# A change to a kernel

A Trainium2 kernel in Tile for eight cores. Each change is traced through the code before it is run; then its result is given, and at the end why.

## The inputs

From the reference program:

~~~python
D_MODEL = 1024
BATCH = 1
SEQ = 1024
DEPTH = 1
CHUNK = 64
N_MEM = 256
GDN_HEAD_DIM = 128
GDN_WIDTH = D_MODEL
GDN_HEADS = GDN_WIDTH // GDN_HEAD_DIM
CONV_WIDTH = 4
GLA_HEADS = 4
GLA_KEY_WIDTH = D_MODEL // 2
GLA_VAL_WIDTH = D_MODEL
GLA_KEY_DIM = GLA_KEY_WIDTH // GLA_HEADS
GLA_VAL_DIM = GLA_VAL_WIDTH // GLA_HEADS
GLA_GATE_RANK = 16
GLA_GATE_TAU = 16.0
XATTN_HEADS = 4
XATTN_HEAD_DIM = D_MODEL // XATTN_HEADS
D_FF = 4 * D_MODEL
NORM_EPS = 1e-6
IN_SIZES = (GDN_WIDTH, GDN_WIDTH, GDN_WIDTH, GDN_WIDTH, GDN_HEADS, GDN_HEADS,
            GLA_KEY_WIDTH, GLA_KEY_WIDTH, GLA_VAL_WIDTH, GLA_VAL_WIDTH, GLA_GATE_RANK,
            D_MODEL, D_MODEL)
IN_WIDTH = 4 * GDN_WIDTH + 2 * GDN_HEADS + 2 * GLA_KEY_WIDTH + 2 * GLA_VAL_WIDTH + GLA_GATE_RANK + 2 * D_MODEL
kernel_name = "hybrid_gdn_gla_gated_merge_xattn_sqrelu"
_drawn_inputs = setup_float32
def setup_float32(seed: int = 0) -> dict:
    key = jax.random.key(0)
    ks = iter(jax.random.split(key, 32))
    nrm = lambda shape, scale: jax.random.normal(next(ks), shape, jnp.float32) * scale
    gain = lambda n: 1.0 + nrm((DEPTH, n), 0.02)
    a_log = jnp.log(jax.random.uniform(next(ks), (DEPTH, GDN_HEADS), jnp.float32, 1.0, 16.0))
    dt = jnp.exp(jax.random.uniform(next(ks), (DEPTH, GDN_HEADS), jnp.float32, np.log(1e-3), np.log(1e-1)))
    dt_bias = dt + jnp.log(-jnp.expm1(-dt))
    return {
        "x": nrm((BATCH, SEQ, D_MODEL), 1.0),
        "mem": nrm((BATCH, N_MEM, D_MODEL), 1.0),
        "norm_mix_g": gain(D_MODEL),
        "w_in": nrm((DEPTH, D_MODEL, IN_WIDTH), D_MODEL ** -0.5),
        "gdn_conv_w": nrm((DEPTH, CONV_WIDTH, 3 * GDN_WIDTH), CONV_WIDTH ** -0.5),
        "gdn_a_log": a_log,
        "gdn_dt_bias": dt_bias,
        "gdn_norm_g": gain(GDN_HEAD_DIM),
        "gla_w_gate2": nrm((DEPTH, GLA_GATE_RANK, GLA_KEY_WIDTH), GLA_GATE_RANK ** -0.5),
        "gla_b_gate": nrm((DEPTH, GLA_KEY_WIDTH), 0.1),
        "gla_norm_g": gain(GLA_VAL_DIM),
        "w_branch_gdn": nrm((DEPTH, GDN_WIDTH, D_MODEL), GDN_WIDTH ** -0.5),
        "w_branch_gla": nrm((DEPTH, GLA_VAL_WIDTH, D_MODEL), GLA_VAL_WIDTH ** -0.5),
        "w_out": nrm((DEPTH, D_MODEL, D_MODEL), D_MODEL ** -0.5),
        "norm_xattn_g": gain(D_MODEL),
        "norm_mem_g": gain(D_MODEL),
        "xattn_wq": nrm((DEPTH, D_MODEL, D_MODEL), D_MODEL ** -0.5),
        "xattn_wk": nrm((DEPTH, D_MODEL, D_MODEL), D_MODEL ** -0.5),
        "xattn_wv": nrm((DEPTH, D_MODEL, D_MODEL), D_MODEL ** -0.5),
        "xattn_wo": nrm((DEPTH, D_MODEL, D_MODEL), D_MODEL ** -0.5),
        "norm_mlp_g": gain(D_MODEL),
        "mlp_w1": nrm((DEPTH, D_MODEL, D_FF), D_MODEL ** -0.5),
        "mlp_w2": nrm((DEPTH, D_FF, D_MODEL), D_FF ** -0.5),
        "norm_final_g": 1.0 + nrm((D_MODEL,), 0.02),
    }
def setup_float32(seed=0):
    import zlib
    import numpy as np
    out = dict(_drawn_inputs(seed))
    spreads = {}
    factors = {'norm_mix_g': 3.325,
     'gdn_norm_g': 8.0,
     'gla_b_gate': 3.995,
     'gla_norm_g': 8.0,
     'norm_xattn_g': 8.0,
     'norm_mem_g': 8.0,
     'norm_mlp_g': 14.066,
     'norm_final_g': 8.426}
    for name, (base, spread) in spreads.items():
        noise = np.random.default_rng([zlib.crc32(name.encode()), seed]).standard_normal(out[name].shape)
        drawn = base * np.exp(spread * noise) if base else spread * noise
        out[name] = __import__('jax').numpy.asarray(drawn.astype(out[name].dtype))
    for name, factor in factors.items():
        out[name] = (out[name] * factor).astype(out[name].dtype)
    return out
def setup_inputs():
    return {k: jnp.asarray(v).astype(jnp.bfloat16) for k, v in setup_float32(0).items()}
~~~

## The kernel

This version passes the check below. Parts that the changes do not touch are left out, as marked.

~~~python
import numpy as np
from concourse import mybir
import concourse.bass as bass
from concourse.libnrt import PhysicalAddress, get_dma_mask_from_physical, logical_to_physical_core_id
BF = mybir.dt.bfloat16
HF = mybir.dt.float16
F32 = mybir.dt.float32
A = mybir.ActivationFunctionType
O = mybir.AluOpType
AX = mybir.AxisListType
ALL = [list(range(8))]
EPS = 1e-6
P = 128
SET6 = "natural_log_exp_and_others"
def input_shard_spec():
    every = ("core_a", "core_b", "hbm")
    pair = ("core_a", "core_b")
    return {
        "x": (None, every, None),
        "mem": (None, every, None),
        "gdn_a_log": (None, every),
        "gdn_dt_bias": (None, every),
# ... lines 23 to 28 left out
def _consts():
    i = np.arange(P)
    ident = np.eye(P, dtype=np.float32)
    upper = (i[:, None] <= i[None, :]).astype(np.float32)
    neg = np.where(i[None, :] >= i[:, None], 0.0, -1e30).astype(np.float32)
    lvl = []
    for l in range(7):
        b = 1 << l
        m = (i[:, None] // (2 * b) == i[None, :] // (2 * b)) & ((i[:, None] // b) % 2 == 1) & ((i[None, :] // b) % 2 == 0)
        lvl.append(-m.T.astype(np.float32))
    gla = ((i[:, None] // 64 == i[None, :] // 64) & (i[None, :] >= i[:, None])).astype(np.float32)
    return np.concatenate([ident, upper, neg], 1), np.concatenate(lvl + [gla], 1).astype(np.float16)
def kernel(tc, ins, outs):
    nc = tc.nc
    out = outs[0]
    PS = bass.MemoryType.PSUM
# ... lines 45 to 47 left out
    id_d = nc.inline_tensor(np.eye(P, dtype=np.float16), name="consti")
    def bc(ap, n, axis=2):
        v = ap.unsqueeze(axis)
        s = list(v.shape)
        s[axis] = n
        return v.to_broadcast(s)
    def fl(ap):
        return ap.rearrange("p a b -> p (a b)")
    def gather(dst, src, stream):
        with tc.collective(replica_groups=ALL, shared_outs=[dst[:]], sems=1, stream=stream) as cc:
            (rs,) = cc.sems
            inc = cc.remote_dma_broadcast_einops(dst[:], src[:], remote_sem=rs, repeat="R p f -> S p R f")
            cc.wait_inc(rs, inc, acquire=[dst[:]])
# ... lines 61 to 76 left out
    def alltoall(dst, src, stream):
        with tc.collective(replica_groups=ALL, shared_outs=[dst[:]], sems=1, stream=stream) as cc:
            (rs,) = cc.sems
            inc = cc.remote_dma_broadcast_einops(dst[:], src[:], remote_sem=rs, rearrange="R p S f -> S p R f")
            cc.wait_inc(rs, inc, acquire=[dst[:]])
    with (
        tc.tile_pool(name="cst", bufs=1) as cst,
        tc.tile_pool(name="xch", bufs=1) as xch,
        tc.tile_pool(name="ring", bufs=8) as ring,
        tc.tile_pool(name="ps", bufs=8, space=PS) as psp,
    ):
        nc.scalar.preload_act_table_set(SET6)
        def bank(name, shape, dt=F32, tag="bank"):
            return psp.tile(shape, dt, name=name, tag=tag)
        rings = [ring]
        def ringt(name, shape):
            rings.append(rings.pop(0))
            return rings[-1].tile(shape, BF, name=name, tag="ring")
        def load_w(name, src, after=None):
            t = ringt(name, [P, 8, 512])
            if after is not None:
                nc.gpsimd.tensor_copy(t[0:1, 0, 0:1], after)
            v = src.rearrange("(k p) c -> p k c", p=P)
            for j in range(4):
                nc.sync.dma_start(out=t[:, 2 * j:2 * j + 2, :], in_=v[:, 2 * j:2 * j + 2, :])
            return t
        w_in = ins["w_in"][0]
        wv3 = lambda off, n: w_in[:, bass.ds(off, n)].rearrange("(k p) c -> p k c", p=P)
        xo = xch.tile([P, 1024], BF, name="xo", tag="arcv")
        nc.sync.dma_start(out=xo[:], in_=ins["x"][0])
        idb = cst.tile([P, P], HF, name="idb")
        nc.sync.dma_start(out=idb[:], in_=id_d[:])
        vraw = cst.tile([32, P], BF, name="vraw")
        for n, nm in enumerate(["norm_mix_g", "norm_mem_g", "norm_xattn_g", "norm_mlp_g"]):
            nc.sync.dma_start(vraw[8 * n:8 * n + 8, :], ins[nm][0].rearrange("(k p) -> k p", p=P))
        spid = nc.sync.partition_id()
        spid0 = nc.partition_id()
        xch_h = [xch.tile([P, 8, 512], HF, name=f"hTr{h}", tag=f"hTr{h}") for h in range(2)]
        mTr = xch.tile([P, 8, 256], HF, name="mTr", tag="brcv")
        kv_snd = xch.tile([P, 512], HF, name="kv_snd")
        a_snd = xch.tile([P, 8, P], HF, name="a_snd")
        b_snd = xch.tile([P, 8, 2 * P], BF, name="b_snd")
        eps = cst.tile([P, 1], F32, name="eps")
        nc.vector.memset(eps[:], EPS)
        ones = cst.tile([P, P], HF, name="ones")
        nc.vector.memset(ones[:], 1.0)
        onesb = cst.tile([P, P], BF, name="onesb")
        nc.vector.memset(onesb[:], 1.0)
        onesf = cst.tile([P, P], F32, name="onesf")
        nc.vector.memset(onesf[:], 1.0)
        tg = [cst.tile([P, 8, P], HF, name=f"tg{b}") for b in range(2)]
        xoT = cst.tile([P, 8, P], BF, name="xoT")
        vec = cst.tile([P, 48], F32, name="vec")
        cf = cst.tile([P, 384], F32, name="cf")
        cb = cst.tile([P, 8 * P], HF, name="cb")
        idf, upf, negf = cf[:, 0:128], cf[:, 128:256], cf[:, 256:384]
        glam = cb[:, 7 * P:8 * P]
        def rsqrt(dst, src, tmp, n, bias=None):
            nc.scalar.activation(tmp, src, A.Ln, bias=eps[0:dst.shape[0]], scale=1.0 / n)
            nc.scalar.activation(dst, tmp, A.Exp, scale=-0.5)
        with (
            tc.tile_pool(name="ph1", bufs=1) as p1,
            tc.tile_pool(name="win", bufs=1) as win,
            tc.tile_pool(name="tb", bufs=8) as tb,
            tc.tile_pool(name="tf", bufs=3) as tf,
        ):
            def t2(name, shape=(P, 1024), dt=HF):
                return tb.tile(list(shape), dt, name=name, tag="t2")
            def t4(name, shape=(P, 1024)):
                return tf.tile(list(shape), F32, name=name, tag="t4")
            w_vn = win.tile([P, 8, 146], BF, name="w_vn")
# ... lines 148 to 152 left out
            def load_slice(i, src):
                t = wsl[i // 4][:, i % 4]
                nc.sync.dma_start(out=t, in_=src)
                return t
            w_k = load_slice(0, wv3(spid * 128 + 1024, P))
            sx, lx, rx = (p1.tile([P, 1], F32, name=n) for n in ("sx", "lx", "rx"))
            junk = t2("junk", dt=BF)
            nc.scalar.activation(junk[:], xo[:], A.Square, accum_out=sx[:])
            rsqrt(rx[:], sx[:], lx[:], 1024)
            idbb = cst.tile([P, P], BF, name="idbb")
            nc.vector.tensor_copy(idbb[:], idb[:])
            xn = t2("xn")
            nc.vector.tensor_scalar(xn[:], xo[:], rx[:], None, O.mult)
            vps = bank("vps", [P, 32], BF)
# ... lines 167 to 170 left out
            hTo = [p1.tile([P, 512], HF, name=f"hTo{h}") for h in range(2)]
            for h in range(2):
                for k in range(4):
                    nc.tensor.transpose(pxt[h][:, k, :], xn[:, (4 * h + k) * P:(4 * h + k + 1) * P], idb)
                nc.vector.tensor_tensor(hTo[h][:].rearrange("p (k s) -> p k s", s=P), pxt[h][:],
                                        bc(g_mix[:, 4 * h:4 * h + 4], P), O.mult)
            gather(xch_h[0], hTo[0], "h0")
            gather(xch_h[1], hTo[1], "h1")
# ... lines 179 to 181 left out
            def behind(t):
                nc.gpsimd.tensor_copy(t, hTo[1][0:1, 0:1])
            behind(cf[0:1, 0:1])
            behind(cb[0:1, 0:1])
            mo = p1.tile([32, 1024], BF, name="mo", tag="zs")
# ... lines 187 to 194 left out
            w_z = win.tile([P, 8, P], BF, name="w_z")
# ... lines 196 to 199 left out
            wkv = [load_slice(6, wk_), load_slice(7, ins["xattn_wv"][0].rearrange("(k p) c -> p k c", p=P))]
            gpid = nc.gpsimd.partition_id()
            vr2 = p1.tile([15, P], BF, name="vr2")
            for sct in range(3):
                nc.gpsimd.dma_start(vr2[3 + 4 * sct:7 + 4 * sct, :],
                                    ins["gdn_conv_w"][0][:, bass.ds(gpid * 128 + sct * 1024, 128)])
            nc.gpsimd.dma_start(vr2[0:1, :], ins["gdn_norm_g"][:])
            nc.gpsimd.dma_start(vr2[1:2, :], ins["gla_norm_g"][:])
            nc.gpsimd.dma_start(vr2[2:3, :], ins["gla_b_gate"][:])
            sc2 = p1.tile([P, 2], BF, name="sc2")
            nc.gpsimd.dma_start(sc2[:, 0:1], ins["gdn_a_log"][0].partition_broadcast(P))
            nc.gpsimd.dma_start(sc2[:, 1:2], ins["gdn_dt_bias"][0].partition_broadcast(P))
            w2g = p1.tile([16, P], BF, name="w2g")
            nc.gpsimd.dma_start(w2g[:], ins["gla_w_gate2"][0])
            rst = p1.tile([P, 1024], BF, name="rst", tag="k2c")
            nc.gpsimd.memset(rst[:], 1.0)
            nc.gpsimd.memset(rst[:].rearrange("p (c s) -> p c s", s=64)[:, :, 0:1], 0.0)
            wg = [load_w(f"wg{i}", w_in[:, 7200 + 512 * i:7200 + 512 * i + 512]) for i in range(4)]
            wbl = [load_w(f"wbl{h}", ins["w_branch_gla"][0][:, 512 * h:512 * h + 512]) for h in range(2)]
            vn = p1.tile([P, 8, P], HF, name="vn")
            gab = p1.tile([P, 8, 18], F32, name="gab")
# ... lines 221 to 223 left out
            def nat(t, ks):
                for k in ks:
                    nc.tensor.matmul(nb[t // 3][:, t % 3, :], hTr(k, t, t + 1)[:, 0, :], w_vn[:, k, :],
                                     start=k == 0 and t % 3 == 0, stop=k == 7, skip_group_check=True)
            def pj(ps, w, h, ks=range(8)):
                for k in ks:
                    nc.tensor.matmul(ps[:], w[:, k, :], hTr(k, 4 * h, 4 * h + 4), start=k == 0, stop=k == 7, skip_group_check=True)
            def small(name):
                return p1.tile([P, 8], F32, name=name)
# ... lines 233 to 240 left out
            lgb = p1.tile([P, 8, 16], HF, name="lgb")
            nc.vector.tensor_copy(lgb[:], gab[:, :, 2:18])
            pj(kb[0], w_k, 0, range(4))
            lgT = p1.tile([16, 1024], HF, name="lgT")
# ... lines 245 to 257 left out
            KQs = p1.tile([P, 8, 2, P], HF, name="KQs", tag="KQs")
            v_s = p1.tile([P, 8, P], HF, name="v_s", tag="v_s")
            cpre = [t2(f"pre{i}") for i in range(3)]
            beta, e1, z, az, sp, g = small("beta"), small("e1"), small("z"), small("az"), small("sp"), small("g")
            ea = p1.tile([P, 1], F32, name="ea")
            dtb = p1.tile([P, 1], F32, name="dtb")
            nc.vector.tensor_copy(dtb[:], sc2[:, 1:2])
            nc.vector.tensor_scalar(z[:], gab[:, :, 0], dtb[:], None, O.add)
            gh2 = p1.tile([P, 2], F32, name="gh2")
            nc.vector.tensor_scalar(gh2[:], vec[:, 32:34], 0.5, None, O.mult)
            cdg = p1.tile([P, 3, 4, P], HF, name="cdg", tag="cdg")
# ... lines 269 to 296 left out
            MAGIC = float(0x5F3759DF)
            I32 = mybir.dt.int32
            def conv_pe(i, h):
                ps = bank(f"cv{i}{h}", [P, 512])
                for d in range(4):
                    b0 = max(512 * h, d)
                    nc.tensor.matmul(ps[:, b0 - 512 * h:512], cdg[:, i, d, :], cpre[i][:, b0 - d:512 * h + 512 - d],
                                     start=d == 0, stop=d == 3, skip_group_check=True)
                th = t2(f"th{i}{h}", (P, 512), F32)
                ins_ = nc.scalar.activation(th[:], ps[:], A.Tanh, scale=0.5)
                if i == 1 and h == 0:
                    tc.keep_in_program_order(ins_)
                return ps, th
            def conv_out(i, h, c):
                dst = v_s[:, 4 * h:4 * h + 4, :] if i == 2 else KQs[:, 4 * h:4 * h + 4, 1 - i, :]
                nc.vector.scalar_tensor_tensor(dst, c[1][:].rearrange("p (c s) -> p c s", s=P), 1.0,
                                               c[0][:].rearrange("p (c s) -> p c s", s=P), O.add, O.mult)
            def newton(dst, src, name, scale, bias, n=8, parts=P):
                a, y, t, u = (p1.tile([parts, n], F32, name=name + n_) for n_ in "aytu")
                nc.vector.tensor_scalar(a[:], src, scale, bias, O.mult, O.add)
                nc.vector.tensor_scalar(t[:].bitcast(I32), a[:].bitcast(I32), 1, None, O.logical_shift_right)
                nc.vector.tensor_scalar(y[:].bitcast(I32), t[:].bitcast(I32), -1.0, MAGIC, O.mult, O.add)
                for it in range(3):
                    nc.vector.tensor_tensor(t[:], y[:], y[:], O.mult)
                    nc.vector.scalar_tensor_tensor(u[:], t[:], -0.5, a[:], O.mult, O.mult)
                    nc.vector.scalar_tensor_tensor(dst if it == 2 else y[:], u[:], 1.5, y[:], O.add, O.mult)
            def square(col, name):
                sq = t2(name + "sq", (P, 8, P), BF)
                for h in range(2):
                    nc.scalar.activation(sq[:, 4 * h:4 * h + 4, :], KQs[:, 4 * h:4 * h + 4, col, :], A.Square)
                return sq
            def sumsq(sq, name):
                ps = bank(name + "ss", [P, 8])
                for c in range(8):
                    nc.tensor.matmul(ps[:, c:c + 1], sq[:, c, :], onesb[:, 0:1], start=True, stop=True)
                return ps
            done = set()
            zs = p1.tile([P, 1024], HF, name="zs", tag="zs")
            lrs = p1.tile([P, 1024], HF, name="lrs")
            lqk = p1.tile([P, 2, 1024], HF, name="lqk", tag="lqk")
            lqT, lkT = lqk[:, 0, :], lqk[:, 1, :]
            rk, br, rq, bh = small("rk"), small("br"), small("rq"), small("bh")
            decT = p1.tile([P, 8, P], HF, name="decT", tag="k2b")
            egc = p1.tile([P, 8, P], HF, name="egc", tag="egc")
            bdg = [p1.tile([P, 8, P], HF, name=f"bdg{i}", tag=f"bd{i}") for i in range(2)]
            KQ = p1.tile([P, 8, 2, P], HF, name="KQ", tag="k4")
            NA = p1.tile([P, 8, 3, P], HF, name="NA")
            RWs, qdecs = [], []
            def need(*names):
                while not done.issuperset(names):
                    yield 0.0
            def f_proj(w, name, evac):
                for h in range(2):
                    ps = bank(f"{name}{h}", [P, 512])
                    for k0 in (0, 4):
                        pj(ps, w, h, range(k0, k0 + 4))
                        yield 1.05
                    evac(h, ps)
                done.add(name)
            def ev_pre(i, eng):
                def ev(h, ps):
                    eng(cpre[i][:, h * 512:(h + 1) * 512], ps[:])
                return ev
            def ev_silu(dst, name):
                def ev(h, ps):
                    th = t2(f"{name}th{h}", (P, 512), F32)
                    nc.scalar.activation(th[:], ps[:], A.Tanh, scale=0.5)
                    nc.vector.scalar_tensor_tensor(dst[:, h * 512:(h + 1) * 512], th[:], 1.0, ps[:], O.add, O.mult)
                return ev
            def ev_lqk(i):
                def ev(h, ps):
                    sl = slice(h * 512, (h + 1) * 512)
                    if i:
                        nc.vector.tensor_copy(lqk[:, i, sl], ps[:])
                    else:
                        nc.scalar.activation(lqk[:, i, sl], ps[:], A.Copy, scale=float(128.0 ** -0.5))
                return ev
            gate_ps = {}
            def f_gates(which, name):
                for i in which:
                    ps = gate_ps[i] = bank(f"gate{i}", [P, 4, P])
                    for m in range(4):
                        for k in range(8):
                            nc.tensor.matmul(ps[:, m, :], wg[i][:, k, m * P:(m + 1) * P], hto(k), start=k == 0, stop=k == 7)
                        yield 0.53
                    if i >= 2:
                        gate_out(i)
                done.add(name)
            def gate_out(i):
                return nc.scalar.activation(tg[i // 2][:, 4 * (i % 2):4 * (i % 2) + 4, :], gate_ps[i][:], A.Tanh, scale=0.5)
            def f_q():
# ... lines 388 to 418 left out
                qdec = p1.tile([P, 8, P], HF, name="qdec", tag="bd1")
                qdecs.append(qdec)
                nc.vector.tensor_tensor(qdec[:], KQ[:, :, 1, :], egc[:], O.mult)
                done.add("qd")
            def f_v():
                RW = p1.tile([P, 8, 2, P], HF, name="RW", tag="RW2")
                RWs.append(RW)
                ps = bank("knat", [P, 8, P], HF)
                for c in range(8):
                    nc.tensor.transpose(ps[:, c, :], KQs[:, c, 0, :], idb)
                yield 0.5
                nc.vector.tensor_tensor(RW[:, :, 1, :], ps[:], bc(begc[:], P), O.mult)
                nc.vector.tensor_tensor(NA[:, :, 2, :], ps[:], bc(kds[:], P), O.mult)
                yield from need("v")
                c = []
# ... lines 434 to 440 left out
                for c in range(8):
                    nc.tensor.transpose(ps[:, c, :], v_s[:, c, :], idb)
                yield 0.5
                nc.vector.tensor_scalar(bh[:], beta[:], 0.5, None, O.mult)
                nc.vector.tensor_tensor(RW[:, :, 0, :], ps[:], bc(bh[:], P), O.mult)
                done.add("rw")
            TAU = 1.0 / 16.0
            bcum = p1.tile([P, 16, 64], F32, name="bcum")
            gel = p1.tile([P, 16], F32, name="gel")
            qt, kt = (p1.tile([P, 1024], BF, name=n) for n in ("qt", "kt"))
            qd, kd = (p1.tile([P, 1024], HF, name=n, tag=tg_) for n, tg_ in (("qd", "k2c"), ("kd", "kd")))
            brc = []
            def f_gla():
                tc.keep_in_program_order(nc.vector.tensor_tensor_scan(fl(bcum[:]), rst[:], fg[:], 0.0, O.mult, O.add))
                yield 0.0
                nc.scalar.activation(gel[:], bcum[:, :, 63], A.Exp, scale=TAU)
                d1 = t4("d1", (P, 16, 64))
                nc.gpsimd.tensor_tensor(d1[:], bcum[:], bc(bcum[:, :, 32], 64), O.subtract)
                d2 = t4("d2", (P, 16, 64))
                nc.gpsimd.tensor_tensor(d2[:], bc(bcum[:, :, 63], 64), bcum[:], O.subtract)
                yield from need("lq", "lk")
                for dst, src, d, sc, nm, fp32 in ((kd, lkT, d2, TAU, "e4x", False), (qt, lqT, d1, TAU, "e1x", True),
                                                  (kt, lkT, d1, -TAU, "e2x", True), (qd, lqT, bcum, TAU, "e3x", False)):
                    e = t4(nm) if fp32 else t2(nm)
                    nc.scalar.activation(e[:], fl(d[:]), A.Exp, scale=sc)
                    (nc.gpsimd if dst in (kd, kt) else nc.vector).tensor_tensor(dst[:], src, e[:], O.mult)
                    yield 0.0
                kdn = p1.tile([P, 8, P], HF, name="kdn", tag="cdg")
                SL = p1.tile([P, 16, P], BF, name="SL", tag="lqk")
                ps = bank("kdn", [P, 8, P], HF)
                for c in range(8):
                    nc.tensor.transpose(ps[:, c, :], kd[:, c * P:(c + 1) * P], idb)
                yield 0.5
                nc.scalar.copy(kdn[:], ps[:])
                yield 0.0
                for q in range(2):
# ... lines 477 to 483 left out
                    for c in range(8):
# ... lines 485 to 488 left out
                        elif n < 15:
                            nc.vector.scalar_tensor_tensor(SL[:, n + 1, :], SL[:, n, :], gel[:, n:n + 1], src, O.mult, O.add)
                        if c % 4 == 3:
                            yield 0.0
                yield from need("qd")
                aT = p1.tile([P, 8, P], HF, name="aT", tag="k2b")
                nc.gpsimd.memset(aT[:], 0.0)
                yield 0.0
                for h in range(2):
                    ps = bank(f"la{h}", [P, 4, P])
                    for c in range(4):
                        sl = slice((4 * h + c) * P, (4 * h + c + 1) * P)
                        nc.tensor.matmul(ps[:, c, :], kt[:, sl], qt[:, sl], start=True, stop=True)
                    yield 0.3
                    nc.vector.copy_predicated(aT[:, 4 * h:4 * h + 4, :], bc(glam.bitcast(mybir.dt.uint16), 4, 1), ps[:])
                yield 0.0
                yield from need("lr")
                for h in range(2):
                    sl = slice(h * 512, (h + 1) * 512)
                    ps = bank(f"lo{h}", [P, 4, 2, 64])
                    for c in range(4):
                        cc = 4 * h + c
                        nc.tensor.matmul(ps[:, c], vn[:, cc, :], aT[:, cc, :], start=True, stop=False, skip_group_check=True)
                        for j in range(2):
                            n = 2 * cc + j
                            if n > 0:
                                nc.tensor.matmul(ps[:, c, j, :], SL[:, n, :], qd[:, n * 64:(n + 1) * 64], start=False, stop=j == 1,
                                                 skip_group_check=True)
                    yield 0.7
                    po = ps[:].rearrange("p a b c -> p (a b c)")
                    sq = t2(f"lsq{h}", (P, 512), BF)
                    nc.scalar.activation(sq[:], po, A.Square)
                    nc.vector.scalar_tensor_tensor(b_snd[:, 4 * h:4 * h + 4, 0:P], ps[:].rearrange("p a b c -> p a (b c)"), gh2[:, 1:2],
                                                   lrs[:, sl].rearrange("p (a b) -> p a b", b=P), O.mult, O.mult)
                    yield 0.0
                    yield 0.0
                    p2 = bank(f"lss{h}", [P, 4, P])
                    nc.tensor.matmul(p2[:], onesb[:], sq[:], start=True, stop=True)
                    yield 0.3
                    nc.scalar.copy(b_snd[:, 4 * h:4 * h + 4, P:2 * P], p2[:])
                yield from need("kv")
                b_rcv = xch.tile([P, 8, 2 * P], BF, name="b_rcv", tag="brcv")
                brc.append(b_rcv)
                alltoall(b_rcv, b_snd, "gla")
                done.add("gla")
            def f_mem():
                sm_, rm_ = (p1.tile([32, 1], F32, name=n) for n in ("smm", "rmm"))
                junk = t2("junkm", (32, 1024), BF)
                nc.scalar.activation(junk[:], mo[:], A.Square, accum_out=sm_[:])
                yield 0.0
                newton(rm_[:], sm_[:], "nm", 1.0 / 1024, EPS, 1, 32)
                mn_ = t2("mn_", (32, 1024))
                nc.vector.tensor_scalar(mn_[:], mo[:], rm_[:], None, O.mult)
                yield 0.0
                ps = bank("mT", [P, 8, 32], HF)
                for k in range(8):
                    nc.tensor.transpose(ps[:, k, :], mn_[:, k * P:(k + 1) * P], idb[0:32, 0:32])
                yield 0.4
                mTo = p1.tile([P, 256], HF, name="mTo")
                nc.vector.tensor_tensor(mTo[:].rearrange("p (k s) -> p k s", s=32), ps[:], bc(g_mem, 32), O.mult)
                gather(mTr, mTo, "mem")
                done.add("mem")
                ps = bank("xoT", [P, 8, P], BF)
                for k in range(8):
# ... lines 553 to 555 left out
            def f_kv():
                mTk = tf.tile([P, 8, 256], HF, name="mTk", tag="t4")
                nc.gpsimd.tensor_copy(mTk[:].rearrange("p k (r s) -> p k r s", s=32), mTr[:].rearrange("p r (k s) -> p k r s", s=32))
                yield 1.0
                yield 1.0
# ... lines 561 to 565 left out
                for t in range(2):
                    for k in range(8):
                        nc.tensor.matmul(ps[:, 256 + t * P:256 + (t + 1) * P], mTk[:, k, t * P:(t + 1) * P], wkv[1][:, k, :],
                                         start=k == 0, stop=k == 7)
                        if k % 4 == 3:
                            yield 0.26
                nc.scalar.copy(kv_snd[:], ps[:])
                done.add("kv")
            import itertools
            bulk = itertools.chain(f_proj(w_q, "q", ev_pre(0, nc.scalar.copy)), f_proj(w_v, "v", ev_pre(2, nc.scalar.copy)),
                                   f_proj(w_lq, "lq", ev_lqk(0)), f_proj(w_lk, "lk", ev_lqk(1)),
                                   f_proj(w_lr, "lr", ev_silu(lrs, "lr")), f_kv(), f_gates((2, 3), "gates"),
# ... lines 578 to 580 left out
            gla = f_gla()
            def fill(us, nside=1):
                for gen in list(side):
                    for _ in range(2 if gen is gla else 1):
                        c = next(gen, None)
                        if c is None:
                            side.remove(gen)
                            break
                        us -= c
                while us > 0:
                    c = next(bulk, None)
                    if c is None:
                        c = next(late, None) if late_on else None
                        if c is None:
                            return
                    us -= c
            ck = [conv_pe(1, h) for h in range(2)]
            fill(0.5)
            for h in range(2):
                conv_out(1, h, ck[h])
# ... lines 601 to 603 left out
            nc.vector.tensor_copy(gc[:], gps[:])
            sq = square(0, "nk")
            fill(1.0)
            gcb = [bank(f"gcb{h}", [P, 4, P]) for h in range(2)]
            for h in range(2):
                nc.tensor.matmul(gcb[h][:], onesf[:], Ug[:, 4 * h:4 * h + 4, :], start=True, stop=True)
            kss = sumsq(sq, "nk")
            newton(rk[:], kss[:], "nk", 1.0, 4.0 * EPS)
            nc.vector.tensor_tensor(br[:], rk[:], beta[:], O.mult)
            brh = p1.tile([P, 8], HF, name="brh")
            nc.vector.tensor_copy(brh[:], br[:])
            nc.vector.tensor_tensor(bdg[0][:], bc(idb, 8, 1), bc(brh[:], P), O.mult)
            fill(1.6)
            gl = small("gl")
            diff = t4("diff", (P, 8, P))
# ... lines 619 to 627 left out
            for h in range(2):
                ps = bank(f"bbk{h}", [P, 4, P])
                nc.tensor.matmul(ps[:], ones[:], bdg[0][:, 4 * h:4 * h + 4, :], start=True, stop=True)
                bbk.append(ps)
            for h in range(2):
                nc.vector.tensor_tensor(KQ[:, 4 * h:4 * h + 4, 0, :], KQs[:, 4 * h:4 * h + 4, 0, :], bbk[h][:], O.mult)
            fill(1.0)
            ge, kds, begc = small("ge"), small("kds"), small("begc")
            nc.scalar.activation(ge[:], gl[:], A.Exp)
# ... lines 637 to 646 left out
            for h in range(2):
                for c in range(4):
                    cc = 4 * h + c
                    nc.vector.scalar_tensor_tensor(NA[:, cc, 0, :], nk[h][:, c, :], rk[:, cc:cc + 1], decT[:, cc, :], O.mult, O.mult)
            fill(1.0)
            nc.vector.tensor_tensor(kds[:], kds[:], rk[:], O.mult)
            nc.vector.tensor_tensor(begc[:], begc[:], br[:], O.mult)
            def maskN(l, h):
                Mt = p1.tile([P, 4, P], HF, name=f"M{l}{h}", tag=f"Mt{h}{l % 2}")
                nc.vector.tensor_tensor(Mt[:], NA[:, 4 * h:4 * h + 4, 0, :], bc(cb[:, l * P:(l + 1) * P], 4, 1), O.mult)
                return Mt
            Dp = [[bank(f"Dp{h}{w}", [P, 4, P]) for w in range(2)] for h in range(2)]
            Mts = [maskN(0, h) for h in range(2)]
            for h in range(2):
                nc.tensor.matmul(Dp[h][1][:], idb, bc(idb, 4, 1), start=True, stop=False, skip_group_check=True)
                nc.tensor.matmul(Dp[h][1][:], idb, Mts[h][:], start=False, stop=False, skip_group_check=True)
                nc.tensor.matmul(Dp[h][0][:], idb, bc(idb, 4, 1), start=True, stop=False, skip_group_check=True)
                for c in range(4):
                    nc.tensor.matmul(Dp[h][0][:, c, :], Mts[h][:, c, :], idb, start=False, stop=False, skip_group_check=True)
            def dcopy(l, h):
                new = []
                for w in range(2):
                    if w == 0 and l == 6:
                        new.append(None)
                        continue
                    t = p1.tile([P, 4, P], HF, name=f"D{l}{h}{w}", tag=f"D{h}{w}")
                    nc.scalar.copy(t[:], Dp[h][w][:])
                    new.append(t)
                return new
            Dh = [dcopy(0, h) for h in range(2)]
            Mts = [maskN(1, h) for h in range(2)]
            side += [f_mem(), gla, f_q(), f_v()]
            fill(1.0)
            for l in range(1, 7):
                Pms = []
                for h in range(2):
# ... lines 683 to 685 left out
                    Pm = p1.tile([P, 4, P], HF, name=f"Pm{l}{h}", tag=f"Pm{h}")
                    nc.vector.tensor_copy(Pm[:], psP[:])
                    Pms.append(Pm)
                if l < 6:
                    Mts = [maskN(l + 1, h) for h in range(2)]
                fill(1.6)
                for h in range(2):
                    DT = Dh[h][1]
# ... lines 694 to 698 left out
                    Dh[h] = dcopy(l, h)
                fill(1.6)
            while not done.issuperset(("rw", "qd")):
                fill(0.5)
            RW, qdec = RWs[0], qdecs[0]
            UW = p1.tile([P, 8, 2, P], HF, name="UW", tag="KQs")
            GT = p1.tile([P, 8, P], HF, name="GT", tag="v_s")
            W2n = p1.tile([P, 8, P], HF, name="W2n", tag="bd0")
            for c in range(0, 8, 2):
                ps = bank(f"uw{c}", [P, 2, 2, P])
                for j in range(2):
                    cc = c + j
                    nc.tensor.matmul(ps[:, j], Dh[cc // 4][1][:, cc % 4, :], RW[:, cc], start=True, stop=True)
                (nc.vector.tensor_copy if c % 4 else nc.scalar.copy)(UW[:, c:c + 2], ps[:])
            fill(1.0)
            for c in range(0, 8, 2):
                ps = bank(f"gm{c}", [P, 2, 2, P])
                for j in range(2):
                    cc = c + j
                    nc.tensor.matmul(ps[:, j], UW[:, cc, 1, :], NA[:, cc, 1:3, :], start=True, stop=True)
                nc.vector.tensor_tensor(GT[:, c:c + 2, :], qdec[:, c:c + 2, :], ps[:, :, 0, :], O.subtract)
                nc.scalar.activation(W2n[:, c:c + 2, :], ps[:, :, 1, :], A.Copy, scale=-1.0)
            late = iter(())
            while not done.issuperset(("gates", "lr", "z", "kv")):
                fill(1.0)
            yb = obn = None
            def onorm_a(h):
                ops = gops[h]
                sq = t2(f"osq{h}", (P, 512), BF)
                nc.scalar.activation(sq[:], fl(ops[:]), A.Square)
                t = t2(f"ozg{h}", (P, 512), F32)
                nc.vector.scalar_tensor_tensor(t[:], fl(ops[:]), gh2[:, 0:1], zs[:, h * 512:(h + 1) * 512], O.mult, O.mult)
                return sq, t
            def onorm_b(h, sq, t):
                p2 = bank(f"oss{h}", [P, 512])
                nc.tensor.matmul(p2[:], onesb[:], sq[:], start=True, stop=True)
                tmp = t2(f"oln{h}", (P, 512), F32)
                rb = t2(f"orb{h}", (P, 512), F32)
                rsqrt(rb[:], p2[:], tmp[:], 128.0)
                nc.vector.tensor_tensor(fl(a_snd[:])[:, h * 512:(h + 1) * 512], t[:], rb[:], O.mult)
            def gla_norm():
                nonlocal yb, obn
                yt = xch.tile([P, 2048], F32, name="ybt", tag="hTr1")
                ybt = [yt, brc[0]]
                yb = ybt[0][:, 0:1024].rearrange("p (k s) -> p k s", s=P)
                sst = ybt[0][:, 1024:1536].rearrange("p (k s) -> p k s", s=P)
                obn = ybt[0][:, 1536:2048].bitcast(HF).rearrange("p (k s) -> p k s", s=P)
                bss = ybt[1][:].rearrange("p (h j) f -> p h j f", j=2)
                nc.vector.tensor_tensor(sst, bss[:, :, 0, P:2 * P], bss[:, :, 1, P:2 * P], O.add)
                sln = t2("sln", (P, 4, P), F32)
                srb = t2("srb", (P, 4, P))
                rsqrt(srb[:], sst, sln[:], 256.0)
                nc.vector.tensor_tensor(obn.rearrange("p (h j) f -> p h j f", j=2), bss[:, :, :, 0:P], bc(srb[:], 2, 2), O.mult)
            kv_rcv = xch.tile([P, 8, 512], HF, name="kv_rcv", tag="hTr0")
            gather(kv_rcv, kv_snd, "kv")
            def f_yb():
                for hh in range(2):
                    ps = bank(f"yb{hh}", [P, 4, P])
                    for m in range(4):
                        for k in range(8):
                            nc.tensor.matmul(ps[:, m, :], wbl[hh][:, k, m * P:(m + 1) * P], obn[:, k, :], start=k == 0, stop=k == 7)
                        yield 0.53
                    nc.vector.scalar_tensor_tensor(yb[:, 4 * hh:4 * hh + 4, :], tg[1][:, 4 * hh:4 * hh + 4, :], 1.0, ps[:], O.add, O.mult)
            tc.keep_in_program_order(nc.scalar.preload_act_table_set(SET6))
            late_on = True
            early = "gla" in done
            late = f_gates((0, 1), "late")
            S = [None]
            gops = []
            for n in range(8):
                if n % 4 == 0:
                    ops = bank(f"go{n}", [P, 4, P])
                    gops.append(ops)
                if n < 7:
                    sps = bank(f"gs{n}", [P, P])
                    nc.tensor.matmul(sps[:], NA[:, n, 2, :], UW[:, n, 0, :], start=True, stop=n == 0)
                    if n > 0:
                        nc.tensor.matmul(sps[:], W2n[:, n, :], S[n][:], start=False, stop=True)
                    st = p1.tile([P, P], HF, name=f"S{n}", tag=f"S{n % 3}")
                    if n == 0:
                        nc.vector.tensor_copy(st[:], sps[:])
                    else:
                        nc.vector.scalar_tensor_tensor(st[:], S[n][:], ge[:, n:n + 1], sps[:], O.mult, O.add)
                    S.append(st)
                nc.tensor.matmul(ops[:, n % 4, :], UW[:, n, 0, :], NA[:, n, 1, :], start=True, stop=n == 0)
                if n > 0:
                    nc.tensor.matmul(ops[:, n % 4, :], S[n][:], GT[:, n, :], start=False, stop=True)
                fill(0.45)
                if n == 2 and early:
                    gla_norm()
                    late = itertools.chain(late, f_yb())
                if n == 4:
                    on0 = onorm_a(0)
                if n == 5:
                    onorm_b(0, *on0)
            on1 = onorm_a(1)
            fill(0.45)
            onorm_b(1, *on1)
            a_rcv = xch.tile([P, 8, P], HF, name="a_rcv", tag="arcv")
            alltoall(a_rcv, a_snd, "gdn")
            fill(100.0)
            if not early:
                while "gla" not in done:
                    fill(0.0)
                gla_norm()
                late = f_yb()
                fill(100.0)
            tc.keep_in_program_order(gate_out(0))
            tc.keep_in_program_order(gate_out(1))
            tc.keep_in_program_order(nc.scalar.preload_act_table_set(SET6))
            wbg = [load_w(f"wbg{h}", ins["w_branch_gdn"][0][:, 512 * h:512 * h + 512]) for h in range(2)]
            wo = [load_w(f"wo{h}", ins["w_out"][0][:, 512 * h:512 * h + 512]) for h in range(2)]
            wq = [load_w(f"wq{h}", ins["xattn_wq"][0][:, 512 * h:512 * h + 512]) for h in range(2)]
        with (
            tc.tile_pool(name="tail", bufs=1, reuse_waits="tile") as p2,
            tc.tile_pool(name="ring2", bufs=5, reuse_waits="tile") as ring2,
        ):
            def lin(w2, rhs, name, evac, mid=None):
                ps = [bank(f"{name}{hh}", [P, 4, P]) for hh in range(2)]
                for kh in range(2):
                    for hh in range(2):
                        for m in range(4):
                            for k in range(4 * kh, 4 * kh + 4):
                                nc.tensor.matmul(ps[hh][:, m, :], w2[hh][:, k, m * P:(m + 1) * P], rhs[:, k, :], start=k == 0 and m == 0, stop=k == 7,
                                                 skip_group_check=True)
                        if mid and (kh, hh) in mid:
                            mid[kh, hh]()
                        if kh:
                            evac(hh, ps[hh])
# ... lines 828 to 831 left out
            mg = p2.tile([P, 8, P], HF, name="mg")
            def ev_a(hh, ps):
                s = slice(4 * hh, 4 * hh + 4)
                ya = p2.tile([P, 4, P], F32, name=f"ya{hh}")
                nc.vector.scalar_tensor_tensor(ya[:], tg[0][:, s, :], 1.0, ps[:], O.add, O.mult)
                nc.vector.tensor_tensor(mg[:, s, :], ya[:], yb[:, s, :], O.add)
            lin(wbg, a_rcv, "ya", ev_a)
            def load_pair(nm, key):
                return [load_w(f"{nm}{h}", ins[key][0][:, 512 * h:512 * h + 512]) for h in range(2)]
            x1 = p2.tile([P, 8, P], F32, name="x1")
            xg1 = p2.tile([P, 8, P], HF, name="xg1")
            sq1 = p2.tile([P, 8, P], BF, name="sq1")
            def resid(dst, dg, dsq, base, gvec, scale):
                def ev(hh, ps):
                    s = slice(4 * hh, 4 * hh + 4)
                    nc.vector.scalar_tensor_tensor(dst[:, s, :], ps[:], scale, base[:, s, :], O.mult, O.add)
                    nc.vector.tensor_tensor(dg[:, s, :], dst[:, s, :], bc(gvec[:, s], P), O.mult)
                    nc.scalar.activation(dsq[:, s, :], dst[:, s, :], A.Square)
                return ev
            lin(wo, mg, "x1", resid(x1, xg1, sq1, xoT, g_xat, 0.5))
            def rownorm(sqt, name):
                ps = bank(name, [P, 1])
                for k in range(8):
                    nc.tensor.matmul(ps[:], sqt[:, k, :], onesb[:, 0:1], start=k == 0, stop=k == 7)
                r = p2.tile([P, 1], F32, name=name + "r")
                t = p2.tile([P, 1], F32, name=name + "t")
                rsqrt(r[:], ps[:], t[:], 1024.0)
                return r
            r1s = p2.tile([P, 1], F32, name="r1s")
            def rn1():
                r1 = rownorm(sq1, "rn1")
                nc.vector.tensor_scalar(r1s[:], r1[:], 1.0 / 16.0, None, O.mult)
            qx = p2.tile([P, 8, P], HF, name="qx")
            pr = p2.tile([P, 4, 256], HF, name="pr")
            mx, nb, sm, ri = (p2.tile([P, 4], F32, name=n) for n in ("mx", "nb", "sm", "ri"))
            scp = [None, None]
            def ev_q(hh, ps):
                (nc.vector.tensor_copy if hh else nc.scalar.copy)(qx[:, 4 * hh:4 * hh + 4, :], ps[:])
            def scores(hp):
                ps = bank(f"sc{hp}", [P, 2, 256])
# ... lines 872 to 889 left out
            prT = p2.tile([P, 8, P], HF, name="prT")
            ox = p2.tile([P, 8, P], HF, name="ox")
            for hh in range(2):
                ps = bank(f"prT{hh}", [P, 4, P], HF)
                for i in range(4 * hh, 4 * hh + 4):
                    nc.tensor.transpose(ps[:, i - 4 * hh, :], pr[:, i // 2, (i % 2) * P:(i % 2 + 1) * P], idb)
                (nc.scalar.copy if hh == 0 else nc.vector.tensor_copy)(prT[:, 4 * hh:4 * hh + 4, :], ps[:])
            for hh in range(2):
                ps = bank(f"ox{hh}", [P, 4, P])
                for m in range(4):
                    cg = 4 * hh + m
                    for mt in range(2):
                        nc.tensor.matmul(ps[:, m, :], kv_rcv[:, cg, 256 + mt * P:256 + (mt + 1) * P], prT[:, 2 * (cg // 2) + mt, :],
                                         start=mt == 0, stop=mt == 1)
                (nc.scalar.copy if hh == 0 else nc.vector.tensor_copy)(ox[:, 4 * hh:4 * hh + 4, :], ps[:])
            x2 = p2.tile([P, 8, P], F32, name="x2")
            xg2 = p2.tile([P, 8, P], HF, name="xg2")
            sq2 = p2.tile([P, 8, P], BF, name="sq2")
            lin(wxo, ox, "x2", resid(x2, xg2, sq2, x1, g_mlp, 1.0))
            af = p2.tile([P, 32, P], BF, name="af")
            for jj in range(0, 8, 2):
                if jj:
                    w1 = [load_w(f"w1_{jj + i}", ins["mlp_w1"][0][:, 512 * (jj + i):512 * (jj + i) + 512]) for i in range(2)]
                def ev_m(hh, ps):
                    j = jj + hh
                    rl = p2.tile([P, 4, P], HF, name=f"rl{j}", tag=f"rl{j % 2}")
                    nc.scalar.activation(rl[:], ps[:], A.Relu)
                    nc.vector.tensor_tensor(af[:, 4 * j:4 * j + 4, :], rl[:], rl[:], O.mult)
                lin(w1, xg2, f"m1_{jj}", ev_m)
            r2 = rownorm(sq2, "rn2")
            r2q = p2.tile([P, 1], F32, name="r2q")
            nc.vector.tensor_tensor(r2q[:], r2[:], r2[:], O.mult)
            x2n = p2.tile([P, 1024], F32, name="x2n", tag="x1")
# ... lines 923 to 928 left out
            gfin = p2.tile([P, 1024], BF, name="gfin")
# ... lines 930 to 939 left out
            x3 = p2.tile([P, 1024], F32, name="x3", tag="x2")
            x3g = p2.tile([P, 1024], F32, name="x3g")
            s3 = p2.tile([P, 2], F32, name="s3")
            jk = p2.tile([P, 1024], BF, name="jk", tag="qx")
# ... lines 944 to 947 left out
            st = p2.tile([P, 1], F32, name="st")
            nc.vector.tensor_tensor(st[:], s3[:, 0:1], s3[:, 1:2], O.add)
            r3 = p2.tile([P, 1], F32, name="r3")
            t3 = p2.tile([P, 1], F32, name="t3")
            rsqrt(r3[:], st[:], t3[:], 1024.0)
            mine = p2.tile([P, 1024], BF, name="mine", tag="prT")
# ... lines 954 to 958 left out
            parts = [p2.tile([P, n, 1024], BF, name=f"every{i}") for i, n in enumerate((3, 2, 2))]
# ... lines 960 to 968 left out
~~~

## The check

Each version is built for the chip and then run in the instruction-level simulator with its race detector on. The run must end, and the outputs must be finite and agree with the reference within bounds. A version can fail by a data race, a semaphore race, a deadlock, NaN or inf, wrong values, a read of memory that it has not written, or a refusal by the build. The simulator fills memory that was never written with NaN and refuses most reads of bytes that still belong to an earlier tile. Tile gives a tile its slot at its first write; tiles of one tag take their slots in the order in which the code first writes them, while other ready work may be reordered; a deadlock over slots is found when the kernel is built.

## Change 1, to the kernel above

~~~diff
--- before.py
+++ after.py
@@ -115,7 +115,7 @@
         mTr = xch.tile([P, 8, 256], HF, name="mTr", tag="brcv")
         kv_snd = xch.tile([P, 512], HF, name="kv_snd")
         a_snd = xch.tile([P, 8, P], HF, name="a_snd")
-        b_snd = xch.tile([P, 8, 2 * P], BF, name="b_snd")
+        b_snd = xch.tile([P, 8, P + 2], BF, name="b_snd")
         eps = cst.tile([P, 1], F32, name="eps")
         nc.vector.memset(eps[:], EPS)
         ones = cst.tile([P, P], HF, name="ones")
@@ -522,12 +522,14 @@
                                                    lrs[:, sl].rearrange("p (a b) -> p a b", b=P), O.mult, O.mult)
                     yield 0.0
                     yield 0.0
-                    p2 = bank(f"lss{h}", [P, 4, P])
-                    nc.tensor.matmul(p2[:], onesb[:], sq[:], start=True, stop=True)
-                    yield 0.3
-                    nc.scalar.copy(b_snd[:, 4 * h:4 * h + 4, P:2 * P], p2[:])
+                    if h == 0:
+                        lss = bank("lss", [P, 8])
+                    for c in range(4):
+                        nc.tensor.matmul(lss[:, 4 * h + c:4 * h + c + 1], sq[:, c * P:(c + 1) * P], onesb[:, 0:1], start=True, stop=True)
+                yield 0.0
+                nc.vector.tensor_copy(b_snd[:].bitcast(F32)[:, :, P // 2], lss[:])
                 yield from need("kv")
-                b_rcv = xch.tile([P, 8, 2 * P], BF, name="b_rcv", tag="brcv")
+                b_rcv = xch.tile([P, 8, P + 2], BF, name="b_rcv", tag="brcv")
                 brc.append(b_rcv)
                 alltoall(b_rcv, b_snd, "gla")
                 done.add("gla")
@@ -736,19 +738,27 @@
                 rb = t2(f"orb{h}", (P, 512), F32)
                 rsqrt(rb[:], p2[:], tmp[:], 128.0)
                 nc.vector.tensor_tensor(fl(a_snd[:])[:, h * 512:(h + 1) * 512], t[:], rb[:], O.mult)
-            def gla_norm():
+            def gla_norm_a():
+                bss = brc[0][:].bitcast(F32)[:, :, P // 2].rearrange("p (h j) -> p h j", j=2)
+                sst, sln, srb = (p1.tile([P, 4], F32, name=n) for n in ("sst", "sln", "srb"))
+                nc.vector.tensor_tensor(sst[:], bss[:, :, 0], bss[:, :, 1], O.add)
+                rsqrt(srb[:], sst[:], sln[:], 256.0)
+                dg = t2("sdg", (P, 4, P))
+                nc.gpsimd.tensor_tensor(dg[:], bc(idb, 4, 1), bc(srb[:], P), O.mult)
+                return dg
+            def gla_norm_b(dg):
                 nonlocal yb, obn
                 yt = xch.tile([P, 2048], F32, name="ybt", tag="hTr1")
-                ybt = [yt, brc[0]]
-                yb = ybt[0][:, 0:1024].rearrange("p (k s) -> p k s", s=P)
-                sst = ybt[0][:, 1024:1536].rearrange("p (k s) -> p k s", s=P)
-                obn = ybt[0][:, 1536:2048].bitcast(HF).rearrange("p (k s) -> p k s", s=P)
-                bss = ybt[1][:].rearrange("p (h j) f -> p h j f", j=2)
-                nc.vector.tensor_tensor(sst, bss[:, :, 0, P:2 * P], bss[:, :, 1, P:2 * P], O.add)
-                sln = t2("sln", (P, 4, P), F32)
-                srb = t2("srb", (P, 4, P))
-                rsqrt(srb[:], sst, sln[:], 256.0)
-                nc.vector.tensor_tensor(obn.rearrange("p (h j) f -> p h j f", j=2), bss[:, :, :, 0:P], bc(srb[:], 2, 2), O.mult)
+                yb = yt[:, 0:1024].rearrange("p (k s) -> p k s", s=P)
+                obn = yt[:, 1024:1536].bitcast(HF).rearrange("p (k s) -> p k s", s=P)
+                ps = bank("srow", [P, 4, P])
+                nc.tensor.matmul(ps[:], ones[:], dg[:], start=True, stop=True)
+                nc.vector.tensor_tensor(obn.rearrange("p (h j) f -> p h j f", j=2),
+                                        brc[0][:, :, 0:P].rearrange("p (h j) f -> p h j f", j=2), bc(ps[:], 2, 2), O.mult)
+            def gla_norm():
+                gla_norm_b(gla_norm_a())
+            S = [None]
+            yb = obn = None
             kv_rcv = xch.tile([P, 8, 512], HF, name="kv_rcv", tag="hTr0")
             gather(kv_rcv, kv_snd, "kv")
             def f_yb():
@@ -763,7 +773,6 @@
             late_on = True
             early = "gla" in done
             late = f_gates((0, 1), "late")
-            S = [None]
             gops = []
             for n in range(8):
                 if n % 4 == 0:
@@ -784,16 +793,18 @@
                 if n > 0:
                     nc.tensor.matmul(ops[:, n % 4, :], S[n][:], GT[:, n, :], start=False, stop=True)
                 fill(0.45)
-                if n == 2 and early:
-                    gla_norm()
-                    late = itertools.chain(late, f_yb())
                 if n == 4:
                     on0 = onorm_a(0)
                 if n == 5:
                     onorm_b(0, *on0)
+                    if early:
+                        dg = gla_norm_a()
             on1 = onorm_a(1)
-            fill(0.45)
+            if early:
+                gla_norm_b(dg)
             onorm_b(1, *on1)
+            if early:
+                late = itertools.chain(late, f_yb())
             a_rcv = xch.tile([P, 8, P], HF, name="a_rcv", tag="arcv")
             alltoall(a_rcv, a_snd, "gdn")
             fill(100.0)
~~~

### Trace

1. The hunks, in order.
- Hunk 1: `b_snd` shrinks from `[P, 8, 256]` to `[P, 8, 130]` BF, in pool `xch`.
- Hunk 2 (f_gla): two banks `lss0`/`lss1` `[P,4,P]` become one bank `lss` `[P,8]`, filled by eight one-column matmuls. One VectorE copy writes it to an F32 view of `b_snd`. `b_rcv` (tag `brcv`) becomes `[P,8,130]`. One yield per `h` goes, and one is added after the loop.
- Hunk 3: `gla_norm` splits into `_a` (new p1 tiles `sst`, `sln`, `srb`; t2 tile `sdg`) and `_b` (`ybt` in tag `hTr1`, bank `srow`). `S = [None]` moves up, and `yb = obn = None` is set again.
- Hunk 4: the old `S = [None]` goes.
- Hunk 5: the call at `n == 2` goes. `_a` runs at `n == 5`, `_b` after `onorm_a(1)`, `f_yb` is chained after `onorm_b(1)`, and one `fill(0.45)` disappears.

2. Byte layout of `b_snd`. A row is 130 × 2 = 260 bytes, and 260 / 4 = 65, so `b_snd[:].bitcast(F32)` is `[P, 8, 65]`. Index `P // 2` = 64 covers bytes 256–259, which are BF elements 128 and 129. The data write `b_snd[:, 4 * h:4 * h + 4, 0:P]` covers bytes 0–255. Is any byte sent unwritten? Both `h` together cover rows 0–7 of the first part, and the `[P,8]` copy covers the last four bytes of every row. Row starts are multiples of 260, hence of 4, so the F32 accesses are element aligned, as the Trainium skill's SBUF page asks.

3. Values in `lss`. `matmul(lss[:, 4 * h + c:...], sq[:, c * P:(c + 1) * P], onesb[:, 0:1])` computes `sq_c.T @ 1`: the contraction runs over partitions (value dims), and the output is `[128 tokens, 1]`. First trip h=0, c=0 writes column 0; h=0, c=3 column 3; h=1, c=0 column 4; last h=1, c=3 column 7. Each column has exactly one matmul with `start=True`. Does a later `start` spoil column 0? The PSUM page of the Trainium skill says `first_mm` clears bits, not data, over the bank, and nothing accumulates here afterwards. The existing `sumsq` has the same one-column form into a `[P, 8]` bank. All eight columns are written before the copy reads them.

4. The exchange. Destination core S receives `b_rcv[p, R, f]` from `b_snd[p, S, f]` of sender R. For f < 128, p is the value dim and f the token. For the last four bytes, p is the token within chunk S and the F32 is sender R's partial sum for it. The copy `rearrange="R p S f -> S p R f"` keeps the partition, so the token stays on its partition. The DMA has equal dtypes at both ends, so the two BF halves travel as bits. As BF numbers those halves are meaningless, and some would read as NaN. Does any instruction do arithmetic on them as BF? The only BF read of `b_rcv` is `brc[0][:, :, 0:P]`, which excludes them; the other read is through the F32 view. The DMA merely copies them.

5. `gla_norm_a`. `bss` is `[P,8]` with step 65, split to `(h j)` = 4 × 2; `bss[:, :, 0]` has step 130. `sst[token, h]` is the sum of two halves of head h, matching the old `(h j)` split. `rsqrt(..., 256.0)` uses `eps[0:128]` and gives `srb`. `dg[t, h, s] = idb[t, s] * srb[t, h]`, through `bc(idb, 4, 1)` and `bc(srb[:], P)`, both `[P,4,P]`. The operation is on GpSimd, with SBUF operands alone. Mixed HF and F32 inputs already occur there in `kt` (`lkT` HF times `e` F32). The fp16 rounding of the factor equals the old one, where `srb` was an HF tile.

6. `gla_norm_b`. `ones.T @ dg` gives `ps[q, h, s] = srb[s, h]` on every partition, as the off-diagonal terms are zero. Output: 4 × 128 = 512 fp32, one bank. The multiply takes BF SBUF `[P,4,2,P]` and `bc(ps[:], 2, 2)` `[P,4,2,P]`, with one PSUM input, and writes HF in SBUF. `obn` is F32 columns 1024–1535, i.e. 1024 HF elements, shaped `[P,8,128]`; `yb` is 0–1023, disjoint. Columns 1536–2047 are never written, and no printed line reads them.

7. Names. `gla_norm_b` has `nonlocal yb, obn`; the kernel assigns both, the second time before either call site. `f_yb` reads them only once started, and it is chained after `_b`. `S` is set before the loop. `brc[0]` exists whenever `early` holds, since `brc.append` precedes `done.add("gla")`. In the other path `gla_norm()` follows `while "gla" not in done`.

8. PSUM slots. `lss` now lives across the `lo1` bank: from the first matmul at h=0 to the copy after h=1. Can nine banks be live in program order? f_gla reaches this point only after `need("qd")` and `need("lr")`, and `qd` is set at the printed end of f_q. If the levels still run, `Dp` holds 4; `lss` and `lo1` make 6; bulk holds one proj, kv or gate bank, 7; f_v could hold `knat`, conv pairs or its last transpose, if it were still unfinished. Parts of f_q and f_v are left out. f_gla must first pass its scan, four exponentials, `kdn`, the `SL` loop and `la`, more than a dozen yields at two per `fill`, while f_v advances on each fill from the same start. Its printed yields are few, so f_v should be done by then. The level's `psP` banks are copied before `fill` is called.

9. The late window. If f_gla is not early, gate0, gate1, go0/go4, gs, `lss` and `lo1` come to about seven. In the early path at `srow`: gate0, gate1, go4, `srow`, then `oss1`, five. Some of these need a later bank to be released (`lss` needs `lo1`, go0/go4 need later gs banks), and the gates wait for `gate_out` as before.

10. t2 slots (8). `sdg` is first written at n=5, after `oln0`/`orb0`; then `osq1`, `ozg1`, and `sdg` is read by `srow` before `oln1`, `orb1`. At most five are live.

11. Cross-core waiting. PE reaches `srow` before `oss1`, so the `gdn` send waits for the `gla` receive. Does `gla` wait for `gdn` on any core? Its send depends on `b_snd` and on `b_rcv`'s slot, whose former tile `mTr` is read by f_kv, covered by `need("kv")`. None depends on `a_snd`, so no cycle closes.

12. Reuse and space. `ybt` takes `hTr1` later than before, after `done` includes `z`, `lr`, `kv`, so the former readers are already written in code. `b_rcv` at 2080 bytes fits `mTr`'s 4096-byte slot. `b_snd` loses 2016 bytes, while three `[P,4]` F32 tiles add little.

13. Weighing. The riskiest new access is the F32 word inside the BF row, and it closes on `tensor_copy(b_snd[:].bitcast(F32)[:, :, P // 2], lss[:])`, which writes all eight words before the send. Residual risk lies in the longer-lived `lss` bank beside left-out generator lines, and in the raw fp32 bits carried as BF. No fault follows from the printed lines, so the forecast is a pass.

Verdict before the run: it passes the check (chance of passing: 77 in 100).

### Result

The version produced NaN or inf.

~~~text
concourse.bass_interp.WorkerFailure: Worker process crashed during simulation: 3 (exit code 1), 5 (exit code 1)
Worker 3 raised bass_rust.NonfiniteError: b_snd_130 has 1 nan elements, 0.006009615384615385%
(The other workers' errors are in this exception's `raised`, and on stderr.)
~~~

## Trying a fix

Worker 3 names one NaN in `b_snd`; 0.0060096% is 1 in 16640, and 128 × 8 × 130 = 16640, so the whole tile is judged as BF elements, as `alltoall` reads it through `src[:]`. Worker 5 also crashed; its message is not shown. `tensor_copy(b_snd[:].bitcast(F32)[:, :, P // 2], lss[:])` puts an fp32 sum into BF elements 128 and 129. The low half holds mantissa bits only; where its bits 14 to 7 are all ones with a nonzero rest, it is a BF NaN. Steps 4 and 13 saw such halves and wrongly took the copy as harmless. One repair is a declared dtype finite for both contents. F32 serves: the exponent of a word packed from two finite BF values comes from its high BF half. `b_rcv` is declared F32 with it, so that the DMA keeps equal dtypes at both ends.

~~~diff
--- before.py
+++ after.py
@@ -116,5 +116,5 @@
         kv_snd = xch.tile([P, 512], HF, name="kv_snd")
         a_snd = xch.tile([P, 8, P], HF, name="a_snd")
-        b_snd = xch.tile([P, 8, P + 2], BF, name="b_snd")
+        b_snd = xch.tile([P, 8, P // 2 + 1], F32, name="b_snd")
         eps = cst.tile([P, 1], F32, name="eps")
         nc.vector.memset(eps[:], EPS)
@@ -519,5 +519,5 @@
                     sq = t2(f"lsq{h}", (P, 512), BF)
                     nc.scalar.activation(sq[:], po, A.Square)
-                    nc.vector.scalar_tensor_tensor(b_snd[:, 4 * h:4 * h + 4, 0:P], ps[:].rearrange("p a b c -> p a (b c)"), gh2[:, 1:2],
+                    nc.vector.scalar_tensor_tensor(b_snd[:].bitcast(BF)[:, 4 * h:4 * h + 4, 0:P], ps[:].rearrange("p a b c -> p a (b c)"), gh2[:, 1:2],
                                                    lrs[:, sl].rearrange("p (a b) -> p a b", b=P), O.mult, O.mult)
                     yield 0.0
@@ -528,7 +528,7 @@
                         nc.tensor.matmul(lss[:, 4 * h + c:4 * h + c + 1], sq[:, c * P:(c + 1) * P], onesb[:, 0:1], start=True, stop=True)
                 yield 0.0
-                nc.vector.tensor_copy(b_snd[:].bitcast(F32)[:, :, P // 2], lss[:])
+                nc.vector.tensor_copy(b_snd[:, :, P // 2], lss[:])
                 yield from need("kv")
-                b_rcv = xch.tile([P, 8, P + 2], BF, name="b_rcv", tag="brcv")
+                b_rcv = xch.tile([P, 8, P // 2 + 1], F32, name="b_rcv", tag="brcv")
                 brc.append(b_rcv)
                 alltoall(b_rcv, b_snd, "gla")
@@ -740,5 +740,5 @@
                 nc.vector.tensor_tensor(fl(a_snd[:])[:, h * 512:(h + 1) * 512], t[:], rb[:], O.mult)
             def gla_norm_a():
-                bss = brc[0][:].bitcast(F32)[:, :, P // 2].rearrange("p (h j) -> p h j", j=2)
+                bss = brc[0][:, :, P // 2].rearrange("p (h j) -> p h j", j=2)
                 sst, sln, srb = (p1.tile([P, 4], F32, name=n) for n in ("sst", "sln", "srb"))
                 nc.vector.tensor_tensor(sst[:], bss[:, :, 0], bss[:, :, 1], O.add)
@@ -755,5 +755,5 @@
                 nc.tensor.matmul(ps[:], ones[:], dg[:], start=True, stop=True)
                 nc.vector.tensor_tensor(obn.rearrange("p (h j) f -> p h j f", j=2),
-                                        brc[0][:, :, 0:P].rearrange("p (h j) f -> p h j f", j=2), bc(ps[:], 2, 2), O.mult)
+                                        brc[0][:].bitcast(BF)[:, :, 0:P].rearrange("p (h j) f -> p h j f", j=2), bc(ps[:], 2, 2), O.mult)
             def gla_norm():
                 gla_norm_b(gla_norm_a())
~~~

The send now reads 65 F32 words per row: 64 hold pairs of finite BF values, hence finite words, and the last holds a finite sum. Rows stay 260 bytes and all bytes are written, so space, slots and order are unchanged. New risk lies in the remote copy with 4-byte elements and the BF views of F32 tiles, though `obn` already views an F32 tile narrower. The later `gla_norm_a` and `gla_norm_b` may not have run yet and could hide a second fault. Chance of passing: 85 in 100.

The patched version passed the check.

The pass confirms that declaring both tiles F32 clears the failure. It does not test the `b_rcv` edits alone, and the patched version was not run on a chip. The try's "128 × 8 × 130 = 16640" is false: that product is 133,120, while 16,640 = 128 × 130, as many elements as one `[P, 130]` slice holds, an eighth of the tile. The same bytes are sent, so the patch only quiets the check; it gives up nothing of the change.

## Why change 1 failed

The check fails on NaN, and judges bytes in the dtype through which they are presented. Before the change `b_snd` held only values written as BF, the sums rounded to BF included, so no half of a wider word was ever read as a number.

On a chip the DMA copies equal-dtype bits and no instruction computes on those halves as BF, so only the checker objects.

The trace in hindsight. Step 4 went wrong. It stated that "some would read as NaN", then asked only whether any instruction does "arithmetic on them as BF" and closed on "The DMA merely copies them." It assumed that a non-finite value counts only when computed on, while the check fails on NaN and `alltoall` takes `src[:]` in the declared dtype. Counting would have helped: each core's `b_snd` has 8 × 128 = 1,024 low halves, and for random bits 254 of 65,536 patterns are BF NaNs, about 1 in 258, so about four hits a core would be expected if the bits were random. Step 13 named the same bits as residual risk and still forecast a pass.

Step 2's layout, 260-byte rows with the word at bytes 256–259, is right, and the patched version keeps it. Step 8 closed on "should be done by then" without counting f_v's yields; no fault is shown there.

To carry over. When fp32 words are packed into a tile declared in a 16-bit float type, check in which dtype each later access presents the bytes, transfers included: the low half of an fp32 word can be a NaN pattern. Declaring the tile F32 keeps packed finite bf16 pairs finite.
